# A change to a kernel

A Trainium2 kernel in raw Bass. Each change is traced through the code before it is run; then its result is given, and at the end why.

## The inputs

From the reference program:

~~~python
D_MODEL = 2048
BATCH = 1
SEQ = 512
DEPTH = 1
DEC_BATCH = 1
DEC_SEQ = 64
PAST_LEN = 128
CHUNK = 64
N_META = 16
HEAD_DIM = 64
MIX_WIDTH = D_MODEL
FOX_WIDTH = MIX_WIDTH // 2
SWA_WIDTH = MIX_WIDTH - FOX_WIDTH
N_FOX_HEADS = FOX_WIDTH // HEAD_DIM
N_SWA_HEADS = SWA_WIDTH // HEAD_DIM
N_SWA_KV = N_SWA_HEADS // 4
SWA_GROUP = N_SWA_HEADS // N_SWA_KV
SWA_KV_WIDTH = N_SWA_KV * HEAD_DIM
WINDOW = 128
WINDOW_CHUNKS = WINDOW // CHUNK
N_BUCKETS = 32
MAX_DISTANCE = 128
Q_BLOCK = 128
ALPHA = (2 * DEPTH) ** 0.25
BETA = (8 * DEPTH) ** -0.25
LN_EPS = 1e-5
NEG = -1e30
SCALE = HEAD_DIM ** -0.5
SPLIT_SIZES = (FOX_WIDTH, FOX_WIDTH, FOX_WIDTH, FOX_WIDTH, N_FOX_HEADS,
               SWA_WIDTH, SWA_KV_WIDTH, SWA_KV_WIDTH, SWA_WIDTH)
IN_COLS = sum(SPLIT_SIZES)
kernel_name = "hybrid_fox_swa_streaming_step"
_drawn_inputs = setup_inputs
def setup_inputs(seed: int = 0) -> dict:
    key = jax.random.key(seed)
    ks = jax.random.split(key, 16)
    swa_len = min(WINDOW, PAST_LEN)
    f32 = jnp.float32
    return {
        "x_prompt": jax.random.normal(ks[0], (BATCH, SEQ, D_MODEL), f32),
        "x_sample": jax.random.normal(ks[1], (DEC_BATCH, DEC_SEQ, D_MODEL), f32),
        "cache_fox_k": jax.random.normal(ks[2], (DEPTH, DEC_BATCH, PAST_LEN, N_FOX_HEADS, HEAD_DIM), f32),
        "cache_fox_v": jax.random.normal(ks[3], (DEPTH, DEC_BATCH, PAST_LEN, N_FOX_HEADS, HEAD_DIM), f32),
        "cache_fox_logf": jax.nn.log_sigmoid(2.0 + jax.random.normal(ks[4], (DEPTH, DEC_BATCH, PAST_LEN, N_FOX_HEADS), f32)),
        "cache_swa_k": jax.random.normal(ks[5], (DEPTH, DEC_BATCH, swa_len, N_SWA_KV, HEAD_DIM), f32),
        "cache_swa_v": jax.random.normal(ks[6], (DEPTH, DEC_BATCH, swa_len, N_SWA_KV, HEAD_DIM), f32),
        "meta_tokens": jax.random.normal(ks[7], (N_META, D_MODEL), f32),
        "w_in": jax.random.normal(ks[8], (DEPTH, D_MODEL, IN_COLS), f32) * D_MODEL ** -0.5,
        "b_forget": 2.0 + 0.5 * jax.random.normal(ks[9], (DEPTH, N_FOX_HEADS), f32),
        "swa_sinks": 0.5 * jax.random.normal(ks[10], (DEPTH, N_SWA_HEADS), f32),
        "rel_bias": 0.1 * jax.random.normal(ks[11], (N_BUCKETS, N_SWA_HEADS), f32),
        "w_out": jax.random.normal(ks[12], (DEPTH, MIX_WIDTH, D_MODEL), f32) * (MIX_WIDTH ** -0.5 * BETA),
        "ln_g": 1.0 + 0.05 * jax.random.normal(ks[13], (DEPTH, D_MODEL), f32),
        "ln_b": 0.02 * jax.random.normal(ks[14], (DEPTH, D_MODEL), f32),
    }
def setup_inputs(seed=0):
    import zlib
    import numpy as np
    out = dict(_drawn_inputs(seed))
    spreads = {}
    factors = {'cache_fox_k': 4.382,
     'cache_fox_v': 3.027,
     'cache_fox_logf': 8.0,
     'swa_sinks': 52.661,
     'rel_bias': 24.237,
     'ln_b': 2.793}
    for name, (base, spread) in spreads.items():
        noise = np.random.default_rng([zlib.crc32(name.encode()), seed]).standard_normal(out[name].shape)
        drawn = base * np.exp(spread * noise) if base else spread * noise
        out[name] = __import__('jax').numpy.asarray(drawn.astype(out[name].dtype))
    for name, factor in factors.items():
        out[name] = (out[name] * factor).astype(out[name].dtype)
    return out
~~~

## The kernel

This version passes the check below. Parts that the changes do not touch are left out, as marked.

~~~python
from contextlib import ExitStack
import numpy as np
import concourse.bass as bass
from concourse import mybir
F32 = mybir.dt.float32
F32R = mybir.dt.float32r
ALU = mybir.AluOpType
ACT = mybir.ActivationFunctionType
AX = mybir.AxisListType.X
P = 128
D_MODEL = 2048
SEQ, DEC_SEQ, PAST, N_META = 512, 64, 128, 16
HD, CHUNK = 64, 64
N_HEADS = 16
WINDOW = 128
N_BUCKETS, MAX_DISTANCE = 32, 128
SCALE = HD ** -0.5
# ... lines 18 to 20 left out
KO = D_MODEL // P
TOK = N_META + SEQ + DEC_SEQ
NQ = SEQ + DEC_SEQ
NEW = N_META + SEQ
C_LEN = NEW + PAST + DEC_SEQ
C_SAMPLE = NEW
FOX_PAIRS = SWA_PAIRS = N_HEADS // 2
PAIRS = FOX_PAIRS + SWA_PAIRS
KV_SETS = FOX_PAIRS + 2
PROJ_TILES = 4 * FOX_PAIRS + 2 * 2 + 2 * SWA_PAIRS
NT = D_MODEL // 512
OUT_TILES = 4 * NT
W_TILES = PROJ_TILES + OUT_TILES
W_LEN = KO * P
X_PARTS = 8
# ... lines 36 to 41 stand in the diff
UNITS = [(index, head) for index in range(5) for head in range(2)]
QTILE = [3, 2, 1, 0, 4]
V_NEW, V_CACHE = 5, 6
def t5_bucket(rel):
    half, exact = N_BUCKETS // 2, N_BUCKETS // 4
    n = abs(rel)
# ... lines 48 to 53 left out
def bias_runs():
    buckets = [t5_bucket(i - 255) for i in range(REL)]
    cuts = [0] + [i for i in range(1, REL) if buckets[i] != buckets[i - 1]] + [REL]
    return [(a, b, buckets[a]) for a, b in zip(cuts, cuts[1:])]
class Fox:
# ... lines 59 to 63 left out
    def first(u):
# ... lines 65 to 98 left out
class Stretch:
    def __init__(self, tiles, n0, own=None, pair=None, kv=None, kind=None, g=None, kvs=None,
                 turn_before=None, keep=False, first=False, final=False):
        self.tiles, self.n0, self.own, self.pair, self.kv = tiles, n0, own, pair, kv
        self.kind, self.g, self.kvs = kind, g, kvs
        self.turn_before, self.keep, self.first, self.final = turn_before, keep, first, final
# ... lines 105 to 111 left out
            score, turn, value = [[min(u + c, self.steps - 1) for u in range(10)] for c in (1, 4, 7)]
        self.score_at, self.turn_at, self.value_at = score, turn, value
        self.out_at = None if kind is None or keep else value[-1] + 2
        self.before_at = 0 if final else 2
# ... lines 116 to 126 stand in the diff
        return 6 if self.final else 4 + p % 2
    def value_bank(self, u):
        return 7 if self.final else 6 + u % 2
    def heads_bank(self, part):
        return (6 if self.final else 4) + part
def build(nc, xT, w_all, w_ff, b_f, lf_cache, k_cache, v_cache, sinks, rel, keep_k, keep_v,
          x_p, x_s, ln_g, ln_b, y_p, y_s, fkT, fvT, lf_out, skT, svT, kept_k, kept_v):
    ctx = ExitStack()
    with ctx:
        place = [(nc.sbuf_base + 63) // 64 * 64]
        def sb(name, shape, dt, at=None):
            size = int(np.prod(shape[1:])) * 4
            if at is None:
                at = place[0]
                place[0] += (size + 31) // 32 * 32
            return nc.alloc_sbuf_tensor_at(name, shape, dt, offset=at)
        def sem(name):
            return ctx.enter_context(nc.semaphore(name))
        xh = sb("xh", [P, KO, TOK], F32R)
        xl = sb("xl", [P, KO, TOK], F32R)
        w_raw_at = place[0]
        w_raw = [sb(f"w_raw{i}", [P, W_LEN], F32) for i in range(2)]
        wh = [sb(f"wh{i}", [P, W_LEN], F32R) for i in range(2)]
        wl = [sb(f"wl{i}", [P, W_LEN], F32R) for i in range(2)]
        stage_at = place[0]
        x_raw = sb("x_raw", [P, KO, TOK], F32)
        mixT = sb("mixT", [P, KO, TOK], F32, at=stage_at)
        rows = sb("rows", [P, MT, D_MODEL], F32, at=stage_at)
        attention_at = place[0] = stage_at + MT * D_MODEL * 4
        cqp = sb("cqp", [P, 5, 2], F32)
        kT = sb("kT", [P, TOK], F32)
        vT = sb("vT", [P, TOK], F32)
        qT = sb("qT", [P, NQ], F32)
        kc = sb("kc", [P, PAST], F32)
# ... lines 161 to 166 stand in the diff
        g_tmp = sb("g_tmp", [P, 2, NQ // 2], F32)
        cq = sb("cq", [P, 5, N_HEADS], F32)
        ident = sb("ident", [P, P], F32)
        causal = sb("causal", [P, P], F32)
        cT = sb("cT", [N_HEADS, C_LEN], F32)
        sink = sb("sink", [P, N_HEADS], F32)
        small = sb("small", [P, 64], F32)
        bf = sb("bf", [N_HEADS, 1], F32)
# ... lines 175 to 181 stand in the diff
        ones = cbc[0:16, 0, 0:TOK]
        lfT = kT[0:16, :]
        more_at, norm_at = attention_at, attention_at + 4 * 4 * W_LEN
        wh += [sb(f"wh{2 + i}", [P, W_LEN], F32R, at=more_at + 2 * i * 4 * W_LEN) for i in range(2)]
        wl += [sb(f"wl{2 + i}", [P, W_LEN], F32R, at=more_at + (2 * i + 1) * 4 * W_LEN) for i in range(2)]
# ... lines 187 to 190 left out
        gain = sb("gain", [P, D_MODEL], F32, at=w_raw_at)
        shift = sb("shift", [P, D_MODEL], F32, at=w_raw_at + 4 * W_LEN)
        ps = ctx.enter_context(nc.psum_tensor("ps", [P, 8, 512], F32))
        T_BANK, O_BANK = 4, 6
        c_rows = nc.dram_tensor("c_rows", [N_HEADS, C_LEN], F32, kind="Internal").ap()
# ... lines 196 to 207 stand in the diff
        bias_made, bias_stored, bias_copied = sem("bias_made"), sem("bias_stored"), sem("bias_copied")
        constants, ones_made = sem("constants"), sem("ones_made")
        row_terms_loaded = sem("row_terms_loaded")
        k_cached, v_cached = sem("k_cached"), sem("v_cached")
        k_stored, v_stored, kept_stored = sem("k_stored"), sem("v_stored"), sem("kept_stored")
        pair_terms = sem("pair_terms")
        silu_tanh = sem("silu_tanh")
        scored, score_read, masked, max_ready = sem("scored"), sem("score_read"), sem("masked"), sem("max_ready")
        max_raw, exp_done, sink_done, total_done, recip_done = (
            sem(n) for n in ("max_raw", "exp_done", "sink_done", "total_done", "recip_done"))
        turned, turned_read = sem("turned"), sem("turned_read")
        valued, value_read = sem("valued"), sem("value_read")
        heads_turned, gated = sem("heads_turned"), sem("gated")
# ... lines 221 to 229 left out
        def whole(engine, run):
# ... lines 231 to 233 left out
            for m in range(2):
                first, n0 = FOX_PAIRS + 4 * m, 4 * FOX_PAIRS + 10 * m
                run(Stretch("vgqk", n0, own=Swa, pair=first, kv=FOX_PAIRS + m, kind=Swa if m else Fox,
                            g=first - 1, kvs=FOX_PAIRS + m, turn_before=first - 2 if m else None, keep=True))
                with engine.Fori(first + 1, first + 4) as g:
                    run(Stretch("gq", 2 * g + (n0 + 2 - 2 * first), own=Swa, pair=g, kind=Swa, g=g - 1,
                                kvs=FOX_PAIRS + m + 1, turn_before=g - 2, keep=True))
            run(Stretch("", PROJ_TILES, kind=Swa, g=PAIRS - 1, kvs=KV_SETS, turn_before=PAIRS - 2, final=True))
        def span(kind_of_tile, h):
# ... lines 243 to 248 stand in the diff
                weights(PROJ_TILES + t + 1, (t + 1) % 2, r // 2, out_free(0, t + 1) if t else None)
        def out_free(nt, q, back=2):
            before, a = divmod(q - back, 4)
            return (out_summed, MT * (nt + before + 1)) if a == 3 else (out_tile_done, 3 * (nt + before) + a + 1)
# ... lines 253 to 256 left out
            return (MT + m) % 8
        def row_range(m):
            return slice(0, P) if m < 4 else slice(P - DEC_SEQ, P)
# ... lines 260 to 278 stand in the diff
                sp.dma_start(dst[:], src.partition_broadcast(P)).then_inc(norm_loaded, 16)
            for m in range(MT):
                for half in range(2):
                    c = slice(half * (D_MODEL // 2), (half + 1) * (D_MODEL // 2))
                    sp.wait_ge(normed, 2 * m + half + 1)
                    out = y_p[m * P:(m + 1) * P, c] if m < 4 else y_s[:, c]
                    sp.dma_start(out, rows[row_range(m), m, c]).then_inc(y_stored, 16)
# ... lines 286 to 294 stand in the diff
            nc.gpsimd.memset(causal[:], 0.0).then_inc(constants, 1)
            pool.wait_ge(constants, 2)
            nc.gpsimd.memset(bias[0:CHUNK, :, 3 * CHUNK:], NEG).then_inc(constants, 1)
            pool.wait_ge(constants, 3)
            nc.gpsimd.memset(bias[CHUNK:P, :, 0:CHUNK], NEG).then_inc(constants, 1)
            pool.wait_ge(constants, 4)
            nc.gpsimd.affine_select(out=ident[:], in_=ident[:], compare_op=ALU.not_equal, fill=1.0, base=0,
                                    pattern=[[-1, P]], channel_multiplier=1).then_inc(constants, 1)
            nc.gpsimd.affine_select(out=causal[:], in_=causal[:], compare_op=ALU.is_ge, fill=NEG, base=0,
                                    pattern=[[-1, P]], channel_multiplier=1).then_inc(constants, 1)
            pool.wait_ge(bias_made, 1)
            pool.dma_start(rel_rows, bias_rows).then_inc(bias_stored, 16)
            pool.wait_ge(c_ready, 3)
# ... lines 308 to 311 left out
            def load_bias(g):
                for i, (a, b, lo, hi) in enumerate(((0, CHUNK, 0, 3 * CHUNK), (CHUNK, P, CHUNK, 2 * P))):
                    base = rel_copies[bass.ds(2 * g - 2 * FOX_PAIRS, 2), a, P - 1 - a + lo:P - a + lo]
                    src = bass.AP(tensor=base.tensor, offset=base.offset,
# ... lines 316 to 361 left out
            for m in range(MT):
# ... lines 363 to 366 left out
                src = x_p[m * P:(m + 1) * P, :] if m < 4 else x_s
                pool.dma_start(rows[row_range(m), m, :], src).then_inc(rows_loaded, 16)
            for s, n in ((v_stored, KV_SETS), (k_stored, KV_SETS), (kept_stored, 2), (lf_stored, 1)):
                pool.wait_ge(s, 16 * n)
        @block.scalar
        def _(act):
# ... lines 373 to 379 stand in the diff
                nc.scalar.activation(wh[slot][:, a:a + W_LEN // 2], w_raw[raw][:, a:a + W_LEN // 2],
                                     ACT.Copy).then_inc(w_high, 1)
            def evacuate(st, k, h):
                tile, n = st.tiles[k], st.n0 + k
                act.wait_ge(projected[h], n + 1)
                first, width = span(tile, h)
                src = ps[:, st.bank(k, h), 0:width]
                if tile == "g":
                    nc.scalar.activation(g_tmp[:, h, :], src, ACT.Tanh, scale=0.5).then_inc(silu_tanh, 1)
                elif tile == "q":
                    nc.scalar.activation(qT[:, first - N_META:first - N_META + width], src, ACT.Copy,
                                         scale=SCALE).then_inc(evacuated[h], 1)
                else:
                    dst, stored = (kT, k_stored) if tile == "k" else (vT, v_stored)
                    if h == 0 and st.kind is not None:
                        act.wait_ge(stored, 16 * st.kv)
                    if h == 0 and st.first and tile == "k":
                        act.wait_ge(lf_stored, 16)
                    nc.scalar.activation(dst[:, first:first + width], src, ACT.Copy).then_inc(evacuated[h], 1)
            def probabilities(st, u):
                index, head = UNITS[u]
                tile, slot, n = QTILE[index], u % 5, 10 * st.g + u + 1
# ... lines 402 to 409 left out
            def keep_turned(st, u):
# ... lines 411 to 415 left out
                for i, piece in enumerate(st.kind.blocks(tile)):
                    p = st.kind.first(u) + i
                    act.wait_ge(turned, st.kind.base(st.g) + p + 1)
                    bank = st.turn_bank(p)
                    j = 0
                    while j < len(piece):
# ... lines 422 to 425 left out
                        src = ps[0:w, bank, j * P:k * P].rearrange("p (b q) -> p b q", q=P)[:, :, 0:q]
                        ins = nc.scalar.activation(pt[0:w, u % 2, b + j:b + k, 0:q], src, ACT.Copy)
                        j = k
                    ins.then_inc(turned_read, 1)
                    b += len(piece)
            def normalize(st, u):
                index, head = UNITS[u]
                slot, n = u % 5, 10 * st.g + u + 1
                q = P if QTILE[index] < 4 else DEC_SEQ
                act.wait_ge(valued, n)
# ... lines 436 to 448 stand in the diff
                    if r == 0 and 1 <= k <= len(st.tiles):
                        evacuate(st, k - 1, 1)
# ... lines 451 to 457 stand in the diff
                        keep_turned(st, u)
                    for u in st.at(st.value_at, s - 1):
                        normalize(st, u)
                    if st.final:
# ... lines 462 to 477 stand in the diff
            with act.Fori(1, NT - 1) as nt:
                for q in range(1, 5):
                    for half in range(2):
                        weights_high(PROJ_TILES + 4 * nt + q, q % 4, half, out_free(nt, q))
# ... lines 482 to 491 left out
        def _(dve):
            def weights_low(n, slot, half, free=None):
                dve.wait_ge(w_high, 2 * n + half + 1)
                a = slice(half * (W_LEN // 2), (half + 1) * (W_LEN // 2))
                nc.vector.tensor_tensor(wl[slot][:, a], w_raw[slot % 2][:, a], wh[slot][:, a].bitcast(F32),
                                        ALU.subtract).then_inc(w_low, 1)
            def silu(st, k, h):
                dve.wait_ge(silu_tanh, 2 * st.pair + h + 1)
                nc.vector.scalar_tensor_tensor(out=at_pair(st.pair, h * (NQ // 2), NQ // 2), in0=g_tmp[:, h, :],
                                               scalar=1.0, in1=ps[:, st.bank(k, h), 0:NQ // 2], op0=ALU.add,
                                               op1=ALU.mult).then_inc(evacuated[h], 1)
# ... lines 503 to 551 left out
            def reciprocals(st, u):
                slot, n = u % 5, 10 * st.g + u + 1
# ... lines 554 to 562 left out
                nc.vector.reciprocal(rc, t).then_inc(recip_done, 1)
            def gate_heads(st, g):
                for i, (first, width) in enumerate(((0, SEQ), (SEQ, DEC_SEQ))):
                    dve.wait_ge(heads_turned, 2 * g + i + 1)
                    m = at_pair(g, first, width)
                    nc.vector.scalar_tensor_tensor(out=m, in0=ps[:, st.heads_bank(i), 0:width], scalar=0.5, in1=m,
                                                   op0=ALU.mult, op1=ALU.mult).then_inc(gated, 1)
            def keep_values(st):
                for i, (rows_, b0, n, bank, j) in enumerate(((N_META, 0, 1, 0, 0), (P, 1, 3, 0, 1),
                                                           (P, 4, 1, 1, 0), (DEC_SEQ, 5, 1, 1, 1))):
                    dve.wait_ge(v_turned, 2 * st.kv + bank + 1)
# ... lines 574 to 579 stand in the diff
                                        ALU.subtract).then_inc(mix_low, 1)
            def run(st):
                if st.final:
# ... lines 583 to 589 stand in the diff
                    if r == 0 and 1 <= k <= len(st.tiles) and st.tiles[k - 1] == "g":
# ... lines 591 to 596 stand in the diff
                        reciprocals(st, u)
                    if st.turn_before is not None and s == st.before_at:
                        gate_heads(st, st.turn_before)
                    if s == st.out_at:
                        gate_heads(st, st.g)
                    if s == st.v_at:
                        keep_values(st)
                    if st.final:
# ... lines 605 to 658 stand in the diff
                return rows[row_range(m), m, bass.ds(nt * 512, 512)]
            def add_residual(nt, m, bank):
                dve.wait_ge(out_summed, MT * nt + m + 1)
                row = at_column_tile(m, nt)
                nc.vector.scalar_tensor_tensor(out=row, in0=row, scalar=ALPHA, in1=ps[row_range(m), bank, :],
                                               op0=ALU.mult, op1=ALU.add).then_inc(residual, 1)
# ... lines 665 to 686 left out
            for m in range(MT):
# ... lines 688 to 694 left out
                nc.vector.reciprocal(rstd[r, 1, m:m + 1], rstd[r, 0, m:m + 1]).then_inc(rstd_ready, 1)
                dve.wait_ge(norm_loaded, 32)
                halves = [slice(i * (D_MODEL // 2), (i + 1) * (D_MODEL // 2)) for i in range(2)]
                for c in halves:
                    nc.vector.scalar_tensor_tensor(out=rows[r, m, c], in0=rows[r, m, c], scalar=moments[r, m, 0:1],
                                                   in1=gain[r, c], op0=ALU.subtract,
                                                   op1=ALU.mult).then_inc(centred, 1)
                dve.wait_ge(rstd_ready, m + 1)
                for i, c in enumerate(halves):
                    dve.wait_ge(centred, 2 * m + i + 1)
                    nc.vector.scalar_tensor_tensor(out=rows[r, m, c], in0=rows[r, m, c], scalar=rstd[r, 1, m:m + 1],
                                                   in1=shift[r, c], op0=ALU.mult, op1=ALU.add).then_inc(normed, 1)
# ... lines 707 to 727 stand in the diff
                q = P if tile < 4 else DEC_SEQ
                if u == 0:
                    for h in range(2):
                        pe.wait_ge(evacuated[h], st.n0)
# ... lines 732 to 737 left out
                elif st.kind is Swa and tile:
                    first = N_META + P * (tile - 1)
# ... lines 740 to 742 left out
                for i, piece in enumerate(pieces):
# ... lines 744 to 748 left out
                    for key, at in piece:
                        ins = nc.tensor.matmul(ps[0:q, st.score_bank(p), at:at + key.shape[1]], query, key,
                                               start=True, stop=True)
                    ins.then_inc(scored, 1)
            def turn(st, u):
                index, head = UNITS[u]
# ... lines 755 to 797 left out
            def turn_values(st):
# ... lines 799 to 802 left out
                for bank, blocks in enumerate((((0, N_META), (N_META, P), (N_META + P, P), (N_META + 2 * P, P)),
                                               ((N_META + 3 * P, P), (NEW, DEC_SEQ)))):
                    for j, (first, w) in enumerate(blocks):
                        ins = nc.tensor.transpose(ps[0:w, T_BANK + bank, j * P:(j + 1) * P],
                                                  vT[:, first:first + w], ident[:])
                    ins.then_inc(v_turned, 1)
            def out_group(tile, slot, ko, m, bank):
# ... lines 810 to 812 left out
                for i, (a, b) in enumerate(((xh, wh), (xh, wl), (xl, wh))):
                    ins = nc.tensor.matmul(ps[:, bank, :], a[:, ko, q0:q0 + P], b[slot][:, w],
# ... lines 815 to 820 left out
            def out_step(s):
                for i in range(GROUPS * s, GROUPS * (s + 1)):
# ... lines 823 to 826 left out
                    if ko == 0:
                        if m < 2:
                            pe.wait_ge(evacuated[m], PROJ_TILES)
                        else:
                            pe.wait_ge(score_read if m < 4 else turned_read, Swa.base(PAIRS - 1))
                    ins = out_group(t, t % 2, ko, m, m)
                    if ko == KO - 1:
                        ins.then_inc(out_summed, 1)
# ... lines 835 to 841 stand in the diff
                    for u in st.at(st.turn_at, s):
                        turn(st, u)
                    for u in st.at(st.score_at, s):
                        score(st, u)
                    if st.turn_before is not None and s == st.before_at:
                        turn_heads(st, st.turn_before)
                    if s == st.out_at:
                        turn_heads(st, st.g)
                    if s == st.v_at:
# ... lines 851 to 875 stand in the diff
                    q = ko // 4
                    out_chunk_waits(4 * nt + q, ko)
                    for m in range(MT):
                        if ko == 0:
                            pe.wait_ge(residual, MT * (nt - 1) + m + 1)
                        ins = out_group(4 * nt + q, q, ko, m, m)
                        if ko == KO - 1:
                            ins.then_inc(out_summed, 1)
                        elif ko % 4 == 3 and m == MT - 1:
                            ins.then_inc(out_tile_done, 1)
            for m in range(MT):
                if last_bank(m) < MT:
                    pe.wait_ge(residual, MT * (NT - 2) + last_bank(m) + 1)
                for ko in range(KO):
                    if m == 0:
                        out_chunk_waits(4 * (NT - 1) + ko // 4, ko)
                    ins = out_group(4 * (NT - 1) + ko // 4, ko // 4, ko, m, last_bank(m))
# ... lines 893 to 898 left out
def kernel(x_prompt, x_sample, cache_fox_k, cache_fox_v, cache_fox_logf, cache_swa_k, cache_swa_v,
# ... lines 900 to 903 left out
    width = N_HEADS * HD
    kv_width = width // 4
    start = np.cumsum([0, width, width, width, width, N_HEADS, width, kv_width, kv_width])
    fq, fk, fv, fg, ff, sq, sk, sv, sg = start
# ... lines 908 to 925 left out
    w_all = np.concatenate([w_proj.reshape(PROJ_TILES, P, W_LEN), w_o.reshape(OUT_TILES, P, W_LEN)])
# ... lines 927 to 929 left out
    def cached_keys(c):
        return c.transpose(1, 2, 0).reshape(-1, P, PAST)
    def cached_values(c):
        return c.reshape(PAST, -1, P).transpose(1, 0, 2)
# ... lines 934 to 940 stand in the diff
        "v_cache": np.concatenate([cached_values(fv_c), cached_values(sv_c)]),
        "sinks": np.asarray(swa_sinks)[0][swa],
        "rel": np.asarray(rel_bias)[:, swa].T,
        "keep_k": sk_c[DEC_SEQ:].reshape(PAST - DEC_SEQ, kv_width),
        "keep_v": sv_c[DEC_SEQ:].reshape(PAST - DEC_SEQ, kv_width),
# ... lines 946 to 956 left out
    ins, args = {}, {}
    for name, a in arrays.items():
        ins[f"in_{name}"] = np.ascontiguousarray(a)
        args[name] = nc.dram_tensor(f"in_{name}", a.shape, F32, kind="ExternalInput").ap()
    for name, shape in outputs.items():
        args[name] = nc.dram_tensor(f"out_{name}", shape, F32, kind="ExternalOutput").ap()
# ... lines 963 to 979 left out
~~~

## The check

Each version is built for the chip and then run in the instruction-level simulator with its race detector on. The run must end, and the outputs must be finite and agree with the reference within bounds. A version can fail by a data race, a semaphore race, a deadlock, NaN or inf, wrong values, a read of memory that it has not written, or a refusal by the build. The simulator fills memory that was never written with NaN and refuses most reads of bytes that still belong to an earlier tile.

## Change 1, to the kernel above

~~~diff
--- before.py
+++ after.py
@@ -36,6 +36,7 @@
 MT = 5
 REL = 384
 STEPS = 8
+GATES_AT = (2 * STEPS + 1, 2 * STEPS + 4, 2 * STEPS + 6, 3 * STEPS + 4)
 GROUPS = 4
 OUT_STEPS = KO * MT // GROUPS
 TILE_STEPS = OUT_STEPS // 4
@@ -116,11 +117,12 @@
         self.v_at = None
         if "v" in tiles:
             self.v_at = value[-1] + 3 if kind else 20
+        self.begin = 2 * STEPS if first else 0
         self.end = max(self.steps, (self.out_at or 0) + 1)
     def at(self, plan, s):
         return [u for u in range(10) if self.kind and plan[u] == s]
     def bank(self, k, h):
-        return h
+        return 2 + h if self.first and k == 1 else h
     def score_bank(self, p):
         return 5 if self.final else 2 + p % 2
     def turn_bank(self, p):
@@ -161,6 +163,7 @@
         v_nat = sb("v_nat", [P, 7, P], F32)
         tb = sb("tb", [P, 5, TOK], F32)
         pt = sb("pt", [P, 2, 5, P], F32)
+        cbc_at = place[0]
         cbc = sb("cbc", [P, 2, C_LEN], F32)
         bias = sb("bias", [P, 2, 2 * P], F32)
         o_nat = sb("o_nat", [P, 5, P], F32)
@@ -175,7 +178,8 @@
         assert place[0] <= nc.sbuf_usable_end, place[0]
         neg_max, total, recip = small[:, 0:5], small[:, 8:13], small[:, 16:21]
         sink_exp, sink_pair, neg_sink = small[:, 24:29], small[:, 32:34], small[:, 34:36]
-        wff = o_nat[:, 0:2, :].rearrange("p a b -> p (a b)")
+        wff_parts = sb("wff_parts", [P, KO, 3, N_HEADS], F32R, at=cbc_at + TOK * 4)
+        wff = o_nat[:, 0:2, :].rearrange("p a (b c) -> p (a b) c", c=N_HEADS)
         bias_rows, relT, lfc = pt[0:16, 0, 0:3, :], pt[0:16, 1, 0, 0:32], pt[0:16, 1, 1, :]
         bias_rows = bias_rows.rearrange("p a b -> p (a b)")
         z, e, u1, wk, az = (tb[0:16, i, :] for i in range(5))
@@ -196,12 +200,15 @@
         rel_rows = nc.dram_tensor("rel_rows", [N_HEADS, REL], F32, kind="Internal").ap()
         rel_copies = nc.dram_tensor("rel_copies", [N_HEADS, P, REL], F32, kind="Internal").ap()
         x_loaded = [sem(f"x_loaded{i}") for i in range(X_PARTS)]
-        small_loaded = sem("small_loaded")
+        wff_loaded, small_loaded = sem("wff_loaded"), sem("small_loaded")
+        wff_high, wff_low = sem("wff_high"), sem("wff_low")
+        w_half_loaded = [sem(f"w_half_loaded{i}") for i in range(4)]
         w_loaded = [sem("w_loaded0"), sem("w_loaded1")]
         x_high, x_low = sem("x_high"), sem("x_low")
         w_high, w_low = sem("w_high"), sem("w_low")
         projected = [sem("projected0"), sem("projected1")]
         evacuated = [sem("evacuated0"), sem("evacuated1")]
+        gates_joined = sem("gates_joined")
         gates_summed, gate_step, gate_exp = sem("gates_summed"), sem("gate_step"), sem("gate_exp")
         c_ready, c_stored, cq_turned, cq_ready = (sem(n) for n in ("c_ready", "c_stored", "cq_turned", "cq_ready"))
         lf_stored = sem("lf_stored")
@@ -243,6 +250,12 @@
             if kind_of_tile in "kv":
                 return h * (TOK // 2), TOK // 2
             return N_META + h * (NQ // 2), NQ // 2
+        opening = [("x", 0), ("w", 0), ("w", 1), ("x", 1), ("x", 2), ("x", 3), ("w", 2), ("w", 3)]
+        opening += [("x", i) for i in range(4, X_PARTS)]
+        def x_part(i):
+            return slice(i * KO // X_PARTS, (i + 1) * KO // X_PARTS)
+        def w_part(i):
+            return i % 2, slice(i // 2 * (W_LEN // 2), (i // 2 + 1) * (W_LEN // 2))
         def out_split(weights, s):
             t, r = divmod(s, TILE_STEPS)
             if r in (1, 3):
@@ -260,19 +273,27 @@
         block = ctx.enter_context(nc.Block())
         @block.sync
         def _(sp):
-            step = KO // X_PARTS
-            for i in range(X_PARTS):
-                sp.dma_start(x_raw[:, i * step:(i + 1) * step, :],
-                             xT[:, i * step:(i + 1) * step, :]).then_inc(x_loaded[i], 16)
-                if i == 3:
-                    sp.dma_start(w_raw[0][:], w_all[0]).then_inc(w_loaded[0], 16)
-            sp.dma_start(w_raw[1][:], w_all[1]).then_inc(w_loaded[1], 16)
-            with sp.Fori(1, W_TILES // 2) as j:
-                for i in range(2):
-                    sp.wait_ge(w_high, 4 * j + 2 * i - 2)
-                    sp.wait_ge(w_low, 4 * j + 2 * i - 2)
-                    sp.dma_start(w_raw[i][:], w_all[bass.ds(2 * j + i, 1)].rearrange("a p n -> p (a n)")
-                                 ).then_inc(w_loaded[i], 16)
+            sp.dma_start(wff, w_ff).then_inc(wff_loaded, 16)
+            for what, i in opening:
+                if what == "x":
+                    sp.dma_start(x_raw[:, x_part(i), :], xT[:, x_part(i), :]).then_inc(x_loaded[i], 16)
+                else:
+                    slot, a = w_part(i)
+                    sp.dma_start(w_raw[slot][:, a], w_all[slot, :, a]).then_inc(w_half_loaded[i], 16)
+                if what == "x" and i == 1:
+                    for dst, src in ((bf[:], b_f), (lfc, lf_cache), (relT, rel),
+                                     (sink[:], sinks.partition_broadcast(P))):
+                        sp.dma_start(dst, src).then_inc(small_loaded, 16)
+            def load_weights(n, slot, halves):
+                sp.wait_ge(w_high, halves)
+                sp.wait_ge(w_low, halves)
+                sp.dma_start(w_raw[slot][:], w_all[bass.ds(n, 1)].rearrange("a p n -> p (a n)")
+                             ).then_inc(w_loaded[slot], 16)
+            load_weights(2, 0, 3)
+            with sp.Fori(1, W_TILES // 2 - 1) as j:
+                load_weights(2 * j + 1, 1, 4 * j)
+                load_weights(2 * j + 2, 0, 4 * j + 2)
+            load_weights(W_TILES - 1, 1, 2 * W_TILES - 4)
             for i, (dst, src) in enumerate(((gain, ln_g), (shift, ln_b))):
                 sp.wait_ge(w_high, 2 * (W_TILES - 1 + i))
                 sp.wait_ge(w_low, 2 * (W_TILES - 1 + i))
@@ -286,9 +307,6 @@
             sp.wait_ge(y_stored, 2 * 16 * MT)
         @block.gpsimd
         def _(pool):
-            for dst, src in ((wff, w_ff), (bf[:], b_f), (lfc, lf_cache), (relT, rel),
-                             (sink[:], sinks.partition_broadcast(P))):
-                pool.dma_start(dst, src).then_inc(small_loaded, 16)
             pool.dma_start(kept_k, keep_k).then_inc(kept_stored, 16)
             pool.dma_start(kept_v, keep_v).then_inc(kept_stored, 16)
             nc.gpsimd.memset(ident[:], 0.0).then_inc(constants, 1)
@@ -373,7 +391,7 @@
             def weights_high(n, slot, half, free=None):
                 raw = slot % 2
                 if half == 0:
-                    act.wait_ge(w_loaded[raw], 8 * (n - raw) + 16)
+                    act.wait_ge(w_loaded[raw], 8 * (n - raw))
                     if free is not None:
                         act.wait_ge(*free)
                 a = half * (W_LEN // 2)
@@ -436,13 +454,45 @@
                 act.wait_ge(recip_done, n)
                 nc.scalar.activation(o_nat[0:q, index, HD * head:HD * head + HD], ps[0:q, st.value_bank(u), 0:HD],
                                      ACT.Copy, scale=recip[0:q, slot:slot + 1]).then_inc(value_read, 1)
+            def opening_splits(st):
+                act.wait_ge(wff_loaded, 16)
+                nc.scalar.activation(wff_parts[:, :, 0, :], wff, ACT.Copy).then_inc(wff_high, 1)
+                nc.scalar.activation(wff_parts[:, :, 1, :], wff, ACT.Copy).then_inc(wff_high, 1)
+                for what, i in opening:
+                    if what == "x":
+                        act.wait_ge(x_loaded[i], 16)
+                        nc.scalar.activation(xh[:, x_part(i), :], x_raw[:, x_part(i), :], ACT.Copy
+                                             ).then_inc(x_high, 1)
+                    else:
+                        slot, a = w_part(i)
+                        act.wait_ge(w_half_loaded[i], 16)
+                        nc.scalar.activation(wh[slot][:, a], w_raw[slot][:, a], ACT.Copy).then_inc(w_high, 1)
+                weights_high(2, 0, 0, (projected[1], 1))
+                evacuate(st, 0, 0)
+                evacuate(st, 0, 1)
+                weights_high(2, 0, 1)
+                evacuate(st, 1, 0)
+            def gates(s):
+                if s == GATES_AT[0]:
+                    act.wait_ge(gates_summed, 1)
+                    for h in range(2):
+                        half = slice(h * (TOK // 2), (h + 1) * (TOK // 2))
+                        ins = nc.scalar.activation(e[:, half], ps[32:48, O_BANK + h, 0:TOK // 2], ACT.Copy)
+                    ins.then_inc(gates_joined, 1)
+                    act.wait_ge(gate_step, 2)
+                    nc.scalar.activation(e, az, ACT.Exp, scale=-1.0).then_inc(gate_exp, 1)
+                elif s == GATES_AT[1]:
+                    act.wait_ge(gate_step, 3)
+                    nc.scalar.activation(az, u1, ACT.Ln).then_inc(gate_exp, 1)
             def mixed_high(ko):
                 act.wait_ge(gated, 2 * ko + 2)
                 nc.scalar.activation(xh[:, ko, 0:NQ], mixT[:, ko, 0:NQ], ACT.Copy).then_inc(mix_high, 1)
             def run(st):
                 if st.final:
                     mixed_high(0)
-                for s in range(st.end + 1):
+                if st.first:
+                    opening_splits(st)
+                for s in range(st.begin, st.end + 1):
                     k, r = divmod(s, STEPS)
                     if r == 4 and k < len(st.tiles):
                         evacuate(st, k, 0)
@@ -451,7 +501,9 @@
                     if k < len(st.tiles) and r in (1, 4):
                         n = st.n0 + k
                         weights_high(n + 1, (k + 1) % 2, r // 4,
-                                     None if st.first and k == 0 else (projected[1], n))
+                                     (projected[1], n))
+                    if st.first and s in GATES_AT:
+                        gates(s)
                     for u in st.at(st.score_at, s - 1):
                         probabilities(st, u)
                     for u in st.at(st.turn_at, s - 1):
@@ -462,16 +514,6 @@
                         out_split(weights_high, s)
                         for ko in mixed_at(s):
                             mixed_high(ko)
-            for i in range(X_PARTS):
-                part = slice(i * KO // X_PARTS, (i + 1) * KO // X_PARTS)
-                act.wait_ge(x_loaded[i], 16)
-                nc.scalar.activation(xh[:, part, :], x_raw[:, part, :], ACT.Copy).then_inc(x_high, 1)
-            for half in range(2):
-                weights_high(0, 0, half)
-            act.wait_ge(gate_step, 2)
-            nc.scalar.activation(e, az, ACT.Exp, scale=-1.0).then_inc(gate_exp, 1)
-            act.wait_ge(gate_step, 3)
-            nc.scalar.activation(az, u1, ACT.Ln).then_inc(gate_exp, 1)
             whole(act, run)
             act.wait_ge(k_stored, 16 * KV_SETS)
             act.wait_ge(v_stored, 16 * KV_SETS)
@@ -574,6 +616,75 @@
                     nc.vector.tensor_copy(v_nat[0:rows_, b0:b0 + n, :],
                                           ps[0:rows_, T_BANK + bank, j * P:(j + n) * P]
                                           .rearrange("p (b q) -> p b q", q=P)).then_inc(v_ready, 1)
+            def bias_table():
+                for a, b, bucket in bias_runs():
+                    ins = nc.vector.tensor_copy(bias_rows[:, a:b],
+                                                relT[:, bucket:bucket + 1].broadcast_to([16, b - a]))
+                ins.then_inc(bias_made, 1)
+            def opening_splits(st):
+                nc.vector.memset(ones, 1.0).then_inc(ones_made, 1)
+                dve.wait_ge(wff_high, 2)
+                nc.vector.tensor_tensor(wff_parts[:, :, 2, :], wff, wff_parts[:, :, 0, :].bitcast(F32),
+                                        ALU.subtract).then_inc(wff_low, 1)
+                for what, i in opening:
+                    if what == "x":
+                        dve.wait_ge(x_high, i + 1)
+                        nc.vector.tensor_tensor(xl[:, x_part(i), :], x_raw[:, x_part(i), :],
+                                                xh[:, x_part(i), :].bitcast(F32), ALU.subtract).then_inc(x_low, 1)
+                    else:
+                        slot, a = w_part(i)
+                        dve.wait_ge(w_high, i + 1)
+                        nc.vector.tensor_tensor(wl[slot][:, a], w_raw[slot][:, a], wh[slot][:, a].bitcast(F32),
+                                                ALU.subtract).then_inc(w_low, 1)
+                weights_low(2, 0, 0)
+                weights_low(2, 0, 1)
+                silu(st, 1, 0)
+            def gates(s):
+                if s == GATES_AT[0]:
+                    dve.wait_ge(gates_joined, 1)
+                    dve.wait_ge(small_loaded, 4 * 16)
+                    for h in range(2):
+                        half = slice(h * (TOK // 2), (h + 1) * (TOK // 2))
+                        ins = nc.vector.scalar_tensor_tensor(
+                            out=z[:, half], in0=ps[0:16, O_BANK + h, 0:TOK // 2], scalar=bf[:], in1=e[:, half],
+                            op0=ALU.add, op1=ALU.add)
+                    ins.then_inc(gate_step, 1)
+                    dve.wait_ge(gate_step, 1)
+                    nc.vector.scalar_tensor_tensor(out=az, in0=z, scalar=-1.0, in1=z, op0=ALU.mult,
+                                                   op1=ALU.max).then_inc(gate_step, 1)
+                    dve.wait_ge(gate_exp, 1)
+                    nc.vector.tensor_scalar(u1, e, 1.0, None, ALU.add).then_inc(gate_step, 1)
+                    dve.wait_ge(gate_step, 3)
+                    nc.vector.tensor_scalar(wk, u1, -1.0, 1e-30, ALU.add, ALU.max).then_inc(gate_step, 1)
+                    dve.wait_ge(gate_step, 4)
+                    nc.vector.reciprocal(wk, wk).then_inc(gate_step, 1)
+                elif s == GATES_AT[1]:
+                    dve.wait_ge(gate_step, 5)
+                    nc.vector.tensor_tensor(wk, wk, e, ALU.mult).then_inc(gate_step, 1)
+                    dve.wait_ge(gate_step, 6)
+                    dve.wait_ge(gate_exp, 2)
+                    nc.vector.tensor_tensor(wk, wk, az, ALU.mult).then_inc(gate_step, 1)
+                    dve.wait_ge(gate_step, 7)
+                    nc.vector.scalar_tensor_tensor(out=lfT, in0=z, scalar=0.0, in1=wk, op0=ALU.min,
+                                                   op1=ALU.subtract).then_inc(gate_step, 1)
+                    dve.wait_ge(gate_step, 8)
+                    dve.wait_ge(ones_made, 1)
+                    for i, (out, src, start) in enumerate((
+                            (cT[:, 0:NEW], lfT[:, 0:NEW], 0.0), (cT[:, NEW:NEW + PAST], lfc, 0.0),
+                            (cT[:, NEW + PAST:], lfT[:, NEW:], cT[:, NEW + PAST - 1:NEW + PAST]))):
+                        if i == 2:
+                            dve.wait_ge(c_ready, 2)
+                        n = out.shape[1]
+                        nc.vector.tensor_tensor_scan(out, ones[:, 0:n], src, start, ALU.mult,
+                                                     ALU.add).then_inc(c_ready, 1)
+                elif s == GATES_AT[2]:
+                    bias_table()
+                else:
+                    dve.wait_ge(cq_turned, 1)
+                    nc.vector.tensor_copy(cq[:, 0:4, :], ps[:, O_BANK, 0:64].rearrange("p (a b) -> p a b", b=16)
+                                          ).then_inc(cq_ready, 1)
+                    nc.vector.tensor_copy(cq[0:DEC_SEQ, 4, :], ps[0:DEC_SEQ, O_BANK, 64:80]).then_inc(cq_ready, 1)
+                    dve.wait_ge(cq_ready, 2)
             def mixed_low(ko):
                 dve.wait_ge(mix_high, ko + 1)
                 nc.vector.tensor_tensor(xl[:, ko, 0:NQ], mixT[:, ko, 0:NQ], xh[:, ko, 0:NQ].bitcast(F32),
@@ -583,7 +694,9 @@
                     mixed_low(0)
                 if st.kind:
                     pair_constants(st)
-                for s in range(st.end + 1):
+                if st.first:
+                    opening_splits(st)
+                for s in range(st.begin, st.end + 1):
                     k, r = divmod(s, STEPS)
                     if r == 4 and k < len(st.tiles) and st.tiles[k] == "g":
                         silu(st, k, 0)
@@ -591,6 +704,8 @@
                         silu(st, k - 1, 1)
                     if k < len(st.tiles) and r in (1, 4):
                         weights_low(st.n0 + k + 1, (k + 1) % 2, r // 4)
+                    if st.first and s in GATES_AT:
+                        gates(s)
                     for u in st.at(st.score_at, s):
                         scores(st, u)
                     for u in st.at(st.score_at, s - 2):
@@ -605,54 +720,6 @@
                         out_split(weights_low, s)
                         for ko in mixed_at(s):
                             mixed_low(ko)
-            dve.wait_ge(small_loaded, 5 * 16)
-            for a, b, bucket in bias_runs():
-                ins = nc.vector.tensor_copy(bias_rows[:, a:b], relT[:, bucket:bucket + 1].broadcast_to([16, b - a]))
-            ins.then_inc(bias_made, 1)
-            nc.vector.memset(ones, 1.0).then_inc(ones_made, 1)
-            for i in range(X_PARTS):
-                part = slice(i * KO // X_PARTS, (i + 1) * KO // X_PARTS)
-                dve.wait_ge(x_high, i + 1)
-                nc.vector.tensor_tensor(xl[:, part, :], x_raw[:, part, :], xh[:, part, :].bitcast(F32),
-                                        ALU.subtract).then_inc(x_low, 1)
-            for half in range(2):
-                weights_low(0, 0, half)
-            dve.wait_ge(gates_summed, 1)
-            for h in range(2):
-                half = slice(h * (TOK // 2), (h + 1) * (TOK // 2))
-                ins = nc.vector.tensor_scalar(z[:, half], ps[0:16, O_BANK + h, 0:TOK // 2], bf[:], None, ALU.add)
-            ins.then_inc(gate_step, 1)
-            dve.wait_ge(gate_step, 1)
-            nc.vector.scalar_tensor_tensor(out=az, in0=z, scalar=-1.0, in1=z, op0=ALU.mult,
-                                           op1=ALU.max).then_inc(gate_step, 1)
-            dve.wait_ge(gate_exp, 1)
-            nc.vector.tensor_scalar(u1, e, 1.0, None, ALU.add).then_inc(gate_step, 1)
-            dve.wait_ge(gate_step, 3)
-            nc.vector.tensor_scalar(wk, u1, -1.0, 1e-30, ALU.add, ALU.max).then_inc(gate_step, 1)
-            dve.wait_ge(gate_step, 4)
-            nc.vector.reciprocal(wk, wk).then_inc(gate_step, 1)
-            dve.wait_ge(gate_step, 5)
-            nc.vector.tensor_tensor(wk, wk, e, ALU.mult).then_inc(gate_step, 1)
-            dve.wait_ge(gate_step, 6)
-            dve.wait_ge(gate_exp, 2)
-            nc.vector.tensor_tensor(wk, wk, az, ALU.mult).then_inc(gate_step, 1)
-            dve.wait_ge(gate_step, 7)
-            nc.vector.scalar_tensor_tensor(out=lfT, in0=z, scalar=0.0, in1=wk, op0=ALU.min,
-                                           op1=ALU.subtract).then_inc(gate_step, 1)
-            dve.wait_ge(gate_step, 8)
-            dve.wait_ge(ones_made, 1)
-            for i, (out, src, start) in enumerate((
-                    (cT[:, 0:NEW], lfT[:, 0:NEW], 0.0), (cT[:, NEW:NEW + PAST], lfc, 0.0),
-                    (cT[:, NEW + PAST:], lfT[:, NEW:], cT[:, NEW + PAST - 1:NEW + PAST]))):
-                if i == 2:
-                    dve.wait_ge(c_ready, 2)
-                n = out.shape[1]
-                nc.vector.tensor_tensor_scan(out, ones[:, 0:n], src, start, ALU.mult, ALU.add).then_inc(c_ready, 1)
-            dve.wait_ge(cq_turned, 1)
-            nc.vector.tensor_copy(cq[:, 0:4, :], ps[:, O_BANK, 0:64].rearrange("p (a b) -> p a b", b=16)
-                                  ).then_inc(cq_ready, 1)
-            nc.vector.tensor_copy(cq[0:DEC_SEQ, 4, :], ps[0:DEC_SEQ, O_BANK, 64:80]).then_inc(cq_ready, 1)
-            dve.wait_ge(cq_ready, 2)
             whole(dve, run)
             nc.vector.memset(eps[:], LN_EPS).then_inc(eps_ready, 1)
             def at_column_tile(m, nt):
@@ -707,21 +774,53 @@
         @block.tensor
         def _(pe):
             def project(st, k, h, quarter):
-                n, slot = st.n0 + k, k % 2
-                first, width = span(st.tiles[k], h)
-                if quarter == 0 and not (st.first and k == 0):
-                    pe.wait_ge(evacuated[h], n)
+                n = st.n0 + k
+                if quarter == 0:
+                    pe.wait_ge(evacuated[h], 1 if st.first and k == 2 else n)
                 if h == 0 and quarter % 2 == 0:
                     pe.wait_ge(w_low, 2 * n + quarter // 2 + 1)
-                for ko in range(4 * quarter, 4 * quarter + 4):
-                    if st.first and k == 0 and h == 0 and ko % 2 == 0:
-                        pe.wait_ge(x_low, ko // 2 + 1)
+                products(st, k, h, range(4 * quarter, 4 * quarter + 4))
+            def products(st, k, h, chunks):
+                first, width = span(st.tiles[k], h)
+                for ko in chunks:
                     w = slice(ko * P, (ko + 1) * P)
                     for i, (a, b) in enumerate(((wh, xh), (wh, xl), (wl, xh))):
-                        ins = nc.tensor.matmul(ps[:, st.bank(k, h), 0:width], a[slot][:, w], b[:, ko, first:first + width],
+                        ins = nc.tensor.matmul(ps[:, st.bank(k, h), 0:width], a[k % 2][:, w],
+                                               b[:, ko, first:first + width],
                                                start=(ko == 0 and i == 0), stop=(ko == KO - 1 and i == 2))
-                if quarter == 3:
-                    ins.then_inc(projected[h], 1)
+                    if ko == KO - 1:
+                        ins.then_inc(projected[h], 1)
+            def opening_products(st):
+                pe.wait_ge(wff_low, 1)
+                for i in range(X_PARTS):
+                    pe.wait_ge(x_low, i + 1)
+                    chunks = range(x_part(i).start, x_part(i).stop)
+                    for ko in chunks:
+                        w = wff_parts[:, ko, :, :].rearrange("p a b -> p (a b)")
+                        for h in range(2):
+                            half = slice(h * (TOK // 2), (h + 1) * (TOK // 2))
+                            for x in (xh, xl):
+                                ins = nc.tensor.matmul(ps[0:48, O_BANK + h, 0:TOK // 2], w, x[:, ko, half],
+                                                       start=(ko == 0 and x is xh), stop=(ko == KO - 1 and x is xl))
+                    if i == X_PARTS - 1:
+                        ins.then_inc(gates_summed, 1)
+                    for k in range(2):
+                        if i % 4 == 0:
+                            pe.wait_ge(w_low, 2 * (i // 4) + k + 1)
+                        if k == 0 or i < X_PARTS - 2:
+                            for h in range(2):
+                                products(st, k, h, chunks)
+                for h in range(2):
+                    products(st, 1, h, range(x_part(X_PARTS - 2).start, KO))
+            def turn_gates():
+                pe.wait_ge(c_ready, 3)
+                pe.wait_ge(constants, 6)
+                for index in range(5):
+                    tile = QTILE[index]
+                    first, q = (N_META + P * tile, P) if tile < 4 else (NEW + PAST, DEC_SEQ)
+                    ins = nc.tensor.transpose(ps[0:q, O_BANK, 16 * index:16 * index + 16], cT[:, first:first + q],
+                                              ident[0:16, 0:16])
+                ins.then_inc(cq_turned, 1)
             def score(st, u):
                 index, head = UNITS[u]
                 tile, r = QTILE[index], slice(HD * head, HD * head + HD)
@@ -835,7 +934,9 @@
                     elif ko % 4 == 3 and m == MT - 1:
                         ins.then_inc(out_tile_done, 1)
             def run(st):
-                for s in range(st.end):
+                if st.first:
+                    opening_products(st)
+                for s in range(st.begin, st.end):
                     k, r = divmod(s, STEPS)
                     for u in st.at(st.value_at, s):
                         values(st, u)
@@ -851,25 +952,10 @@
                         turn_values(st)
                     if k < len(st.tiles):
                         project(st, k, r // 4, r % 4)
+                    if st.first and s == GATES_AT[3]:
+                        turn_gates()
                     if st.final:
                         out_step(s)
-            pe.wait_ge(small_loaded, 5 * 16)
-            for ko in range(KO):
-                if ko % (KO // X_PARTS) == 0:
-                    pe.wait_ge(x_loaded[ko * X_PARTS // KO], 16)
-                for h in range(2):
-                    ins = nc.tensor.matmul(ps[0:16, O_BANK + h, 0:TOK // 2], wff[:, ko * 16:(ko + 1) * 16],
-                                           x_raw[:, ko, h * (TOK // 2):(h + 1) * (TOK // 2)],
-                                           start=(ko == 0), stop=(ko == KO - 1))
-            ins.then_inc(gates_summed, 1)
-            pe.wait_ge(c_ready, 3)
-            pe.wait_ge(constants, 6)
-            for index in range(5):
-                tile = QTILE[index]
-                first, q = (N_META + P * tile, P) if tile < 4 else (NEW + PAST, DEC_SEQ)
-                ins = nc.tensor.transpose(ps[0:q, O_BANK, 16 * index:16 * index + 16], cT[:, first:first + q],
-                                          ident[0:16, 0:16])
-            ins.then_inc(cq_turned, 1)
             whole(pe, run)
             with pe.Fori(1, NT - 1) as nt:
                 for ko in range(KO):
@@ -934,7 +1020,7 @@
     arrays = {
         "xT": x.T.reshape(KO, P, TOK).transpose(1, 0, 2),
         "w_all": w_all,
-        "w_ff": w[:, ff:ff + N_HEADS].reshape(KO, P, N_HEADS).transpose(1, 0, 2).reshape(P, KO * N_HEADS),
+        "w_ff": w[:, ff:ff + N_HEADS].reshape(KO, P, N_HEADS).transpose(1, 0, 2),
         "b_f": np.asarray(b_forget).reshape(N_HEADS, 1),
         "lf_cache": np.asarray(cache_fox_logf)[0, 0].T,
         "k_cache": np.concatenate([cached_keys(fk_c), cached_keys(sk_c)]),
~~~

### Trace

**Step 1, the hunks in order.**
- Constants: `GATES_AT` = (17, 20, 22, 28).
- `Stretch`: `begin` = 16 for the first stretch; its `bank(1, h)` becomes 2 + h.
- SBUF: `cbc_at`, `wff_parts` inside `cbc`, and a 3-D `wff` on `o_nat`.
- Semaphores: `wff_loaded`, `wff_high`, `wff_low`, four `w_half_loaded`, `gates_joined`.
- `opening`, `x_part`, `w_part`.
- SP: interleaved loads, small loads moved here from Pool, re-indexed weight loop.
- Pool: those loads removed.
- ACT: `w_loaded` threshold 16 lower; `opening_splits`, `gates`; preamble removed.
- DVE: `bias_table`, `opening_splits`, `gates`; preamble removed.
- PE: `project`/`products`, `opening_products`, `turn_gates`; preamble removed.
- Host: `w_ff` shaped [128, 16, 16].

**Step 2, space.** TOK = 592 and C_LEN = 720. `cbc` takes 2·720·4 = 5760 bytes. `ones` holds bytes 0..2367. `wff_parts` is 16·3·16·4 = 3072 bytes, so 2368..5439. There is no overlap and nothing passes the end of `cbc`; 2368 is a multiple of 32. Arena growth is nil.

Can row terms land in `cbc` while PE still reads `wff_parts`? The lines that load them are left out. Pool passes `pool.wait_ge(c_ready, 3)` first among the printed lines, and `c_ready` follows `gates_summed`, placed on the last gate matmul.

**Step 3, weight loads.** W_TILES = 52 + 16 = 68. The opening loads tiles 0 and 1 in halves: index 0 is slot 0 half 0, 1 is slot 1 half 0, 2 is slot 0 half 1, 3 is slot 1 half 1. `load_weights(2, 0, 3)` needs both counts at 3, so both slot 0 halves are consumed. At j = 1, tile 3 waits for 4 and tile 4 for 6. At j = 17, tile 35 waits for 68 = 2·34, so tile 33 is done. At j = 32, tiles 65 and 66 wait for 128 and 130. Tile 67 waits for 132 = 2·66.

On ACT the threshold `8 * (n - raw)` gives 16 for n = 2 and for n = 3, and 528 for 66 and 67, which is 33 loads per slot. Even tiles 2..66 number 33; odd tiles 3..67 number 33. The halves have a semaphore each, so no partial DMA count can satisfy another transfer's wait.

**Step 4, splits and opening products.** ACT raises `x_high` and `w_high` in `opening` order; DVE follows by `i + 1`; `w_high` ends at 4. PE at i = 0 waits `x_low` 1, `w_low` 1 and 2, and multiplies chunks 0 and 1 into banks 0/1 and 2/3. At i = 4 it waits for 3 and 4, the second halves, matching chunks 8..15. At i = 7, k = 0 ends with `projected` at 1 each; k = 1 then runs chunks 12..15 and brings both to 2. Every chunk appears once.

Do interleaved groups clear one another's PSUM bits? The Trainium skill says a first matmul clears its own 2 KiB bank over the quadrants written. The open groups lie in banks 0, 1, 2, 3, 6 and 7, one apiece.

**Step 5, gate arithmetic.** Are all 48 stationary columns written? Thirds 0 and 1 get the high part, third 2 the remainder; DVE waits `wff_high` 2 and PE `wff_low` 1. Rows 0–15 sum high·(xh+xl), rows 32–47 low·(xh+xl); rows 16–31 are filler. ACT copies `ps[32:48, ...]` to `e` on partitions 0–15. DVE adds rows 0–15, `bf` and `e`, with just one PSUM tensor input. The value matches the old product up to rounding.

`e` is overwritten by Exp only after `gate_step` 2, which follows the read into `z`. ACT's PSUM reads precede DVE's through `gates_joined`.

**Step 6, reuse of tile 0 buffers.** `weights_high(2, 0, 0, (projected[1], 1))` overwrites `wh[0]` after tile 0's second group, the last in PE order. DVE writes `wl[0]` after `w_high` 5. In the loop, n + 1 = 3 at s = 17 waits `projected[1]` 2.

PE starts k = 2 in bank 0 on `evacuated[0] >= 1`. Could DVE's `silu` increment meet that instead of the evacuation of v? `silu(st, 1, 0)` waits `silu_tanh` 1, and that tanh follows the v evacuation on ACT, a strict FIFO whose ops increment on completion. For k = 3 the threshold is 3, requiring v, g and q together in any order. Scores use banks 2 and 3, but at u = 0 wait on both counts at 4.

**Step 7, aliases.** `mixT` lies on `x_raw`. The first `silu` writes chunk 0 after `silu_tanh`, which follows `projected[0]` = 2 and hence all `x_low`; the readers have finished. PE no longer reads `x_raw`, so dropping its `x_loaded` waits exposes nothing. `lfT` lies on `kT`: k's evacuation waits `lf_stored`. Pool's store is in left-out lines.

**Step 8, small loads.** Four DMAs raise `small_loaded`; DVE waits 64 at s = 17, before using `bf`, `lfc` and `relT`. PE's old wait existed for `wff`, now on its own semaphore. Left-out lines cannot be checked for another wait on 80.

**Step 9, circular waiting.** The first stretch's constructor line is left out; `"vgqk"` tiles and no `kind` are taken from the opening code's use. At s = 16 ACT does the second tanh, DVE its silu. At s = 17 ACT splits tile 3's first half before `gates`, so DVE's `w_high` 7 arrives; then ACT waits `gate_step` 2 and DVE `gates_joined`, and ACT's wait was preceded by DVE's need. At s = 20 ACT evacuates q from `projected[0]` 3, PE's s = 16..19; Ln follows `gate_step` 3. DVE scans, then `keep_values` meets PE's `turn_values`. At s = 22 `bias_made` frees Pool, which then finds `c_ready` 3. At s = 28 ACT may hold for `lf_stored`, whose printed antecedents lie at s = 20 and 22. PE's `project(3, 1, 0)` needs `evacuated[1]` 3, given at s = 24; `turn_gates` follows, and DVE waits `cq_turned`. ACT's `gates` does nothing at 22 and 28.

**Step 10, bank 6.** The transposes wait `c_ready` 3, after both engines read the sums. DVE copies `cq` before the next stretch, and value products there depend on DVE's later scores.

**Step 11, weighing.** No fault was met. The riskiest new access is `wff_parts` within `cbc`, closed by `pool.wait_ge(c_ready, 3)`; next comes the relaxed `evacuated` threshold, closed by `dve.wait_ge(silu_tanh, ...)`. Doubt remains over left-out waits. The forecast is a pass.

Verdict before the run: it passes the check (chance of passing: 83 in 100).

### Result

The version failed with a data race.

~~~text
RaceCondition: Single-core race (core 0)
READ(ident_73) without proper synchronization with prior op WRITE(ident_73) which is Pool instruction #12, but this READ is only synchronized with Pool instructions through #4.
Prior Instruction I-185 :  PL TensorScalarAffineSelect out=[dt.float32@ident_73_set:[[128, 128], [1, 128]]] in=[R[Pool_val_1065353216_186], dt.float32@ident_73_set:[[128, 128], [1, 128]]] base=0 pattern=[[-1, 128]] channel_multiplier=1 compare_op=AluOpType.not_equal fill_value=nan  update:S[constants]++1
Current Instruction I-3453 :  PE Matmult wait:S[evacuated1]>=1 out=[dt.float32@ps_set+2048:[[4096, 16], [1, 128]]] in=[dt.float32@ident_73_set:[[128, 128], [1, 128]], dt.float32@vT_62_set:[[592, 128], [1, 16]]] start_tensor_calc=True stop_tensor_calc=True is_transpose=True tile_size=(128, 32) tile_position=(0, 0) 
~~~

## Trying a fix

The current instruction is a PE transpose of `vT` through `ident`; the prior one is Pool's `affine_select` on `ident`, Pool #12, while PE is ordered only through #4. That select raises `constants` to 5, and the one on `causal` raises it to 6. The transpose is from `turn_values`, run in the first stretch at s = `v_at` = 20. The removed PE preamble held `pe.wait_ge(constants, 6)` before `whole(pe, run)`; the change moved it into `turn_gates`, at `GATES_AT[3]` = 28, eight steps too late. The printed `evacuated1` wait orders nothing on `ident`. A repair must make PE wait for 6 before its first use of `ident`. The head of `opening_products` restores the old order for every later transpose. DVE still gets the constants through `cq_turned`.

~~~diff
--- before.py
+++ after.py
@@ -792,4 +792,5 @@
                         ins.then_inc(projected[h], 1)
             def opening_products(st):
+                pe.wait_ge(constants, 6)
                 pe.wait_ge(wff_low, 1)
                 for i in range(X_PARTS):
~~~

The wait stands before all PE work, so the transposes at s = 20 follow both selects. Pool reaches `constants` 6 after waiting only on its own earlier counts, so no circle arises, and no later increment is printed that could race. No space or count changes. The remaining risk is a second fault hidden by this one, likely over `bias_rows` or row terms in left-out lines, now that the bias table is made at s = 22. Chance of passing: 80 in 100.

The patched version passed the check.

The run confirms the cause and the order; the patched version was not run on a chip. That the first stretch has no `kind`, and so `v_at` = 20, rests on its left-out constructor line, and the head of `turn_values` is left out too; the message shows that no wait there orders PE after the select on `ident`. The patch cures the fault, but also holds the opening products, which do not read `ident`, behind Pool's constants. The wait kept in `turn_gates` is now redundant. "A repair must make PE wait for 6" is too strict: the select on `ident` is the fifth increment, and 6 also covers `causal`. The guessed second fault did not show.

## Why change 1 failed

The rule is the Trainium skill's big-picture page: engines run in parallel and synchronize only through semaphores, and unsynced access to one memory is a real hazard. Before change 1, one wait ahead of `whole(pe, run)` covered every PE transpose, because PE issues in order. A chip is therefore open to a wrong `v_nat`, although Pool's early start probably makes that rare (not run).

The trace in hindsight. Step 9 passed over the fault. It walks to s = 20 and writes "`keep_values` meets PE's `turn_values`", treating only circular waiting and never the operands of that transpose. `ident[:]` stands in the printed call, and Pool writes it.

Of the waits that left with PE's preamble, step 7 handled `x_loaded` and step 8 `small_loaded`. No step followed `constants`; step 10 mentions only `c_ready` 3 for the moved transposes. Comparing `self.v_at = value[-1] + 3 if kind else 20` with the last entry of `GATES_AT`, 28, shows that the moved wait no longer precedes every reader of `ident`.

The riskiest access named in step 11, `wff_parts` within `cbc`, was not the one at fault. The check found no second fault in the patched version.

To carry over. When a wait moves out of a preamble into a later step, list every access to what the wait covered, on that engine or on one ordered through it, and check that each one that comes before the wait's new place is ordered in some other way.
